# A change to a kernel

A Trainium2 kernel in raw Bass. Each change is traced through the code before it is run; then its result is given, and at the end why.

## The inputs

From the reference program:

~~~python
D_MODEL = 1024
BATCH = 1
SEQ = 256
DEPTH = 2
GRID_W = 64
CTX_LEN = 256
N_MIXERS = 2
N_SUB = 3
D_FF = 2816
MACARON_W = 0.5
NORM_EPS = 1e-6
GDN_DK = 128
GDN_DV = 128
GDN_HEADS = D_MODEL // GDN_DV
GDN_CONV = 5
GDN_CHUNK = 64
GDN_IN = 4 * D_MODEL + 4 * GDN_HEADS
DIFF_HD = 64
DIFF_VD = 2 * DIFF_HD
DIFF_HEADS = D_MODEL // DIFF_VD
DIFF_IN = 3 * D_MODEL
Q_BLOCK = 128
ROPE_BASE = 10000.0
N_GDN = (DEPTH + 1) // 2
N_DIFF = DEPTH // 2
kernel_name = 'hybrid_gdn_diffattn_macaron_dit'
F32 = jnp.float32
_drawn_inputs = setup_inputs
def setup_inputs(seed: int = 0) -> dict:
    key = jax.random.key(seed)
    ks = jax.random.split(key, 24)
    nrm = jax.random.normal
    D = D_MODEL
    dt = jnp.exp(jax.random.uniform(ks[12], (N_GDN, 2, GDN_HEADS), F32, math.log(1e-3), math.log(1e-1)))
    return {
        'x': nrm(ks[0], (BATCH, SEQ, D), F32),
        'c': nrm(ks[1], (BATCH, D), F32),
        'ctx': nrm(ks[2], (BATCH, CTX_LEN, D), F32),
        'c_ctx': nrm(ks[3], (D,), F32),
        'w_mod': nrm(ks[4], (DEPTH, D, N_SUB * 3 * D), F32) * (0.5 * D ** -0.5),
        'b_mod': nrm(ks[5], (DEPTH, N_SUB * 3 * D), F32) * 0.02,
        'norm_pre': 1.0 + 0.02 * nrm(ks[6], (DEPTH, N_SUB, D), F32),
        'norm_post': 1.0 + 0.02 * nrm(ks[7], (DEPTH, N_SUB, D), F32),
        'ffn_w_in': nrm(ks[8], (DEPTH, 2, D, 2 * D_FF), F32) * D ** -0.5,
        'ffn_w_out': nrm(ks[9], (DEPTH, 2, D_FF, D), F32) * D_FF ** -0.5,
        'gdn_w_in': nrm(ks[10], (N_GDN, D, GDN_IN), F32) * D ** -0.5,
        'gdn_conv': nrm(ks[11], (N_GDN, GDN_CONV, 3 * D), F32) * GDN_CONV ** -0.5,
        'gdn_A_log': jnp.log(jax.random.uniform(ks[13], (N_GDN, 2, GDN_HEADS), F32, 1.0, 16.0)),
        'gdn_dt_bias': dt + jnp.log(-jnp.expm1(-dt)),
        'gdn_o_gain': 1.0 + 0.02 * nrm(ks[14], (N_GDN, GDN_DV), F32),
        'gdn_w_out': nrm(ks[15], (N_GDN, D, D), F32) * D ** -0.5,
        'diff_w_in': nrm(ks[16], (N_DIFF, D, DIFF_IN), F32) * D ** -0.5,
        'diff_lambda': nrm(ks[17], (N_DIFF, 4, DIFF_HD), F32) * 0.1,
        'diff_subln': 1.0 + 0.02 * nrm(ks[18], (N_DIFF, DIFF_VD), F32),
        'diff_w_out': nrm(ks[19], (N_DIFF, D, D), F32) * D ** -0.5,
    }
def setup_inputs(seed=0):
    import zlib
    import numpy as np
    out = dict(_drawn_inputs(seed))
    spreads = {}
    factors = {'norm_pre': 4.066,
     'norm_post': 5.508,
     'gdn_o_gain': 8.0,
     'diff_lambda': 5.719,
     'diff_subln': 8.0}
    for name, (base, spread) in spreads.items():
        noise = np.random.default_rng([zlib.crc32(name.encode()), seed]).standard_normal(out[name].shape)
        drawn = base * np.exp(spread * noise) if base else spread * noise
        out[name] = __import__('jax').numpy.asarray(drawn.astype(out[name].dtype))
    for name, factor in factors.items():
        out[name] = (out[name] * factor).astype(out[name].dtype)
    return out
~~~

## The kernel

This version passes the check below. Parts that the changes do not touch are left out, as marked.

~~~python
import math
from contextlib import ExitStack, contextmanager
import numpy as np
import concourse.bass as bass
from concourse import mybir
F32 = mybir.dt.float32
ALU = mybir.AluOpType
ACT = mybir.ActivationFunctionType
AX_X = mybir.AxisListType.X
ds = bass.ds
P = 128
D = 1024
KC = D // P
LAT = 256
CTX = 256
TOK = CTX + LAT
DFF = 2816
FC = DFF // P
DEPTH = 2
NSUB = 3
HEADS = 8
# ... lines 22 to 32 left out
N_SMALL = 9
SLOTS = 4
UNIT = FC * P
MSLOTS = 4
# ... lines 37 to 43 stand in the diff
N_SUMS = 7
MOD_FIRST = 2
MOD_EARLY = [2, 3]
MOD_PE = 4
# ... lines 48 to 53 stand in the diff
    return 2 * n + (1 - v) if n < 5 else 10
def constant_blocks():
    i = np.arange(P)
    s, c = i[:, None], i[None, :]
# ... lines 58 to 83 left out
    at, places = 0, {}
# ... lines 85 to 88 left out
class Steps:
# ... lines 90 to 98 left out
    def loop(self, count, stride):
        with self.eng.Fori(0, count) as i:
            before = self.n
            self.i, self.stride = i, stride
            yield i
            assert self.n - before == stride, (self.n - before, stride)
        self.i, self.n = None, before + count * stride
SEMAPHORES = """
 consts_landed rows_landed ctx_landed x_landed lam_landed unit_started mod_taken
 rows_turned params_ready x_turned x_updated cond_ready banks_set pads_zeroed
 m_rows_copied m_turned m_ready m_scaled m_summed
 acc_done acc_freed silu_done scales_ready
# ... lines 111 to 116 stand in the diff
 conv_done
 ab_turned b_sigmoid a_abs a_exp g_ready G_summed G_exp head_closed
 qkv_ready qk_squared qk_summed sums_copied k_root g_fields gate_exp
 spread_done expg_done subtracted bounded decays_done with_beta m2_done incl_done intra_done qdec_done grams
# ... lines 121 to 129 left out
def hybrid_backbone(nc, x, c, ctx_in, c_ctx, w_mod, b_mod, norm_pre, norm_post, ffn_w_in, ffn_w_out,
# ... lines 131 to 141 left out
    with ExitStack() as ctx:
        def sb(name, shape):
            return ctx.enter_context(nc.sbuf_tensor(name, shape, F32))
        S = {name: ctx.enter_context(nc.semaphore(name)) for name in SEMAPHORES}
        w_landed = [ctx.enter_context(nc.semaphore(f"w_landed{i}")) for i in range(SLOTS)]
        m_landed = [ctx.enter_context(nc.semaphore(f"m_landed{i}")) for i in range(MSLOTS)]
        bank = ctx.enter_context(nc.psum_tensor("bank", [P, 8, 512], F32))
        cst = sb("cst", [P, n_const])
        xs = sb("xs", [P, KC, TOK])
        hs = sb("hs", [P, KC, TOK])
        big = sb("big", [P, 4 * KC, TOK])
# ... lines 153 to 159 left out
        post_scale = sb("post_scale", [P, len(SUBS), 2, KC])
# ... lines 161 to 168 left out
        ROOM = 7464
        room = sb("room", [P, ROOM])
# ... lines 171 to 184 left out
        flat_big = big[:, :, :].rearrange("p a b -> p (a b)")
        flat_hs = hs[:, :, :].rearrange("p a b -> p (a b)")
        carve = Carver(room, ROOM)
        sg = carve(2, TOK)
        sq = carve(2, TOK)
        ssq = carve(TOK)
# ... lines 191 to 193 left out
        t_last = carve(KC // 2, 2 * P)
        u2c = [sg[:, 0, b * LAT:(b + 1) * LAT] for b in range(2)]
        u4c = [sg[:, 1, b * LAT:(b + 1) * LAT] for b in range(2)]
        carve = Carver(cst[:, 2 * P:2 * P + 8 * LAT], 8 * LAT)
# ... lines 198 to 203 stand in the diff
        t4w = [carve(KC // 2, 2 * P), t_last]
        carve = Carver(room, ROOM)
        convp = carve(2, 2 * (LAT + 2 * PAD))
# ... lines 207 to 210 left out
        carve = Carver(mring[:, :, :].rearrange("p a b -> p (a b)"), MSLOTS * D)
        m2t = [carve(2, TOK), carve(2, TOK)]
        decay = [carve(2, TOK), carve(2, TOK)]
        carve = Carver(flat_hs, KC * TOK)
# ... lines 215 to 218 left out
        carve = Carver(room, ROOM)
# ... lines 220 to 241 left out
        carve = Carver(room, ROOM)
# ... lines 243 to 250 left out
        carve = Carver(flat_hs, KC * TOK)
# ... lines 252 to 288 left out
        cond_col = prm[:, names.index("cond"), :]
        side = [slice(CTX, TOK), slice(0, CTX)]
        block = ctx.enter_context(nc.Block())
        def slot(s, k, width):
            return ring[:, s % SLOTS, 0:k * width].rearrange("p (k n) -> p k n", k=k)
        def even(a):
            return a.rearrange("p (k two) n -> p k two n", two=2)[:, :, 0]
        def odd(a):
            return a.rearrange("p (k two) n -> p k two n", two=2)[:, :, 1]
# ... lines 298 to 303 stand in the diff
        @block.sync
        def _(sp):
            sp.dma_start(cst[:, 0:2 * P], consts[:, 0:2 * P]).then_inc(S["consts_landed"], 16)
# ... lines 307 to 318 left out
            for dst, src in small:
                sp.dma_start(dst, src).then_inc(S["rows_landed"], 16)
            sp.dma_start(x_in[:, 0:2, :], ctx_in[0].rearrange("(t p) d -> p t d", p=P)).then_inc(S["ctx_landed"], 16)
            sp.dma_start(x_in[:, 2:4, :], x[0].rearrange("(t p) d -> p t d", p=P)).then_inc(S["x_landed"], 16)
# ... lines 323 to 327 left out
            sp.wait_ge(S["mod_taken"], MSLOTS + 4)
            def load(w, unit, s, k, width, at, rows=P):
                sp.wait_ge(S["unit_started"], unit + 1)
                sp.dma_start(slot(s, k, width), w[:, ds(at, width)].rearrange("(k p) n -> p k n", p=rows)
                             ).then_inc(w_landed[s % SLOTS], 16)
            for n, (kind, l, j) in enumerate(SUBS):
                u = unit0[n]
                if kind == "ffn":
                    w_in, w_out = ffn_w_in[l, j // 2], ffn_w_out[l, j // 2]
                    with sp.Fori(0, FC // 4) as it:
                        for r in range(4):
                            load(w_in, u + it * 4 + r, u + r, KC, 256, it * 512 + (r // 2) * 256 + (r % 2) * DFF)
                    last = FC // 4 * 4
# ... lines 341 to 352 stand in the diff
                    uo = u
                    for i, at in enumerate(parts):
                        for r in range(4):
# ... lines 356 to 362 stand in the diff
                    for r in range(4):
                        load(w_out, uo + r, uo + r, KC, 256, r * 256)
            for t in range(2):
                sp.wait_ge(S["y_out_ready"], t + 1)
                sp.dma_start(out[0, t * P:(t + 1) * P, :], x_rows[:, t, :]).then_inc(S["out_landed"], 16)
            sp.wait_ge(S["out_landed"], 32)
        @block.gpsimd
        def _(pool):
# ... lines 371 to 380 left out
            for u in range(2 * HEADS):
# ... lines 382 to 384 left out
                nc.gpsimd.tensor_tensor(qk_sq[u % 4], big[:, u, :], big[:, u, :], ALU.mult).then_inc(S["qk_squared"], 1)
# ... lines 386 to 425 left out
        def _(pe):
            mm = nc.tensor.matmul
# ... lines 428 to 440 left out
            def mod_sum(i):
                pe.wait_ge(S["m_rows_copied"], i + 1)
                pe.wait_ge(S["m_scaled"], (i - MOD_PE + 1) * KC)
                pe.wait_ge(S["mod_taken"], (i + 1) * KC + MSLOTS)
                for q in range(4):
                    for v in range(2):
                        last = mm(bank[32 * q:32 * q + 2, 4, 0:256], one_of_two[:, 1 - v:3 - v],
                                  m_acc[:, v, q * 256:(q + 1) * 256], start=(v == 0), stop=(v == 1))
                last.then_inc(S["m_summed"], 1)
            def mod_turn(i):
                pe.wait_ge(S["m_rows_copied"], i + 2)
                turn(bank[:, 5, 0:P], mrow[:, 0:P], ident)
                turn(bank[:, 5, P:2 * P], mrow[:, P:2 * P], ident).then_inc(S["m_turned"], 1)
            def unit_wait(unit, s):
                s %= SLOTS
                pe.wait_ge(w_landed[s], (unit - s) * (16 // SLOTS) + 16)
# ... lines 457 to 466 left out
            def post_sum(e):
                pe.wait_ge(S["out_squared"], e * KC + KC)
                pe.wait_ge(S["ssq_added"], (e + 1) * (KC - 1))
                pe.wait_ge(S["x_updated"], KC + 4 * e)
                at = (e % 2) * LAT if e < 8 else LAT
                for t in range(2):
                    last = mm(bank[:, 6, t:t + 1], ssq[:, at + t * P:at + (t + 1) * P], ones[:, 0:1], start=True, stop=True)
                last.then_inc(S["post_sum"], 1)
            def pre_sum(p):
                pe.wait_ge(S["x_summed"], (p + 1) * 3)
                pe.wait_ge(S["h_scaled"], p * 4)
                for t in range(2):
                    for a in range(2):
                        last = mm(bank[:, 7, t:t + 1], ssx[:, a, t * P:(t + 1) * P], ones[:, 0:1], start=(a == 0), stop=(a == 1))
                last.then_inc(S["pre_sum"], 1)
            def post_spread(e):
                pe.wait_ge(S["post_recip"], e + 1)
                for t in range(2):
                    last = mm(bank[:, 6, LAT + t * P:LAT + (t + 1) * P], rt[:, 2 + t:3 + t].to_broadcast([P, P]), ident,
                              start=True, stop=True)
                last.then_inc(S["post_root"], 1)
            def pre_spread(p):
                pe.wait_ge(S["pre_recip"], p + 1)
                for t in range(2):
                    last = mm(bank[:, 7, LAT + t * P:LAT + (t + 1) * P], rt[:, 6 + t:7 + t].to_broadcast([P, P]), ident,
                              start=True, stop=True)
                last.then_inc(S["pre_root"], 1)
# ... lines 494 to 524 left out
            for n, (kind, l, j) in enumerate(SUBS):
# ... lines 526 to 557 left out
                if n in FAST:
# ... lines 559 to 578 left out
                    def ahead_p2(j, between=None):
# ... lines 580 to 582 left out
                        b21 = weights(u0 + j // 2 * 2)[1]
                        last = product(j, b21, j % 2, a12, False, need=(lambda k: between() if k == 1 else None) if between else None)
                        last.then_inc(S["prod2_done"], 1)
                    def pair(j, c, short=False, sum_of=None, turn_of=None):
                        jj, x, z = c % 2, c % 2, 3
                        b11, b21, b12, b22 = weights(u0 + c // 2 * 2)
                        made = w_before + (j - jj) * 2
# ... lines 590 to 625 left out
                    def last_two(j, c, freed):
                        jj, x, z = c % 2, c % 2, 3
                        b22 = weights(u0 + c // 2 * 2)[3]
                        pe.wait_ge(S["u4_copied"], before + j + 1)
                        pe.wait_ge(S["sums_made"], (fast + 1) * N_SUMS)
                        product(x, b22, jj, s4, False).then_inc(S["prod3_done"], 1)
                        pe.wait_ge(S["c22_added"], before + j + 1)
                        product(z, t4w[c // 2], jj, a22, False, first="unit_started" if freed else None).then_inc(S["prod4_done"], 1)
# ... lines 634 to 645 left out
                    if n:
                        pre_spread(p)
# ... lines 648 to 650 left out
                        pair(c, c, short=True, turn_of=MOD_EARLY[c // 2] if n == 0 and c % 2 else None)
                    with pe.Fori(0, (FC - AHEAD - 2) // 4) as it:
                        for c in range(4):
                            pair(it * 4 + (4 + c), c, sum_of=it * 1 + MOD_LOOP[n] if c == 3 else None)
# ... lines 655 to 684 stand in the diff
                        for v in range(2):
                            s = u0 + a + v
                            unit_wait(u0 + i * 2 + v, s)
                            for jj in range(2):
                                pe.wait_ge(S["acc_freed"], g0 + i * 4 + (4 if jj else 2))
                                w = slot(s, KC, 256)
                                for k in range(KC):
                                    if fresh and v == 0 and jj == 0:
                                        pe.wait_ge(S["h_ready"], pre_event(n, 0) * KC + k + 1)
                                    last = mm(bank[:, (g0 + 2 * v + jj) % 4, cols], w[:, k, jj * P:(jj + 1) * P],
                                              hs[:, k, side[0]], start=(k == 0), stop=(k == KC - 1))
                                    if k == 0 and jj == 0:
                                        last.then_inc(S["unit_started"], 1)
                                last.then_inc(S["acc_done"], 1)
# ... lines 699 to 704 left out
                    uo, go = u0 + FC, g0 + 2 * FC
                    def out_group(at, q, v, cols):
                        g = go + q
                        unit = uo + q
# ... lines 709 to 720 left out
                if kind == "gdn":
# ... lines 722 to 754 left out
                    def late_gate(i, half):
                        unit, g = uz + i // 2, gz + i
# ... lines 757 to 933 left out
                    def out_group(at, q, v, cols):
                        r = q // 2
                        unit_wait(uo + r, uo + r)
                        group(go + at * KC + q, go + q, slot(uo + r, KC, 256)[:, :, (q % 2) * P:(q % 2 + 1) * P],
                              lambda k: big[:, 2 * KC + k, cols], cols=LAT,
                              starts=(q == 0) if at == 0 else (q % 2 == 0 and q > 0))
                if kind == "diff":
# ... lines 941 to 948 left out
                    for part in range(2):
                        for r in range(4):
# ... lines 951 to 954 left out
                            for jj in range(2):
                                g = g0 + part * 8 + 2 * r + jj
                                rhs = (lambda k: hs[:, k, CTX:TOK]) if part == 1 else (lambda k: hs[:, k, :])
                                group(g, g, slot(ux, KC, 256)[:, :, jj * P:(jj + 1) * P], rhs,
                                      cols=LAT if part == 1 else TOK, starts=(jj == 0))
# ... lines 960 to 1000 left out
                    def square_sum(h):
                        of("attn_squared", h, 1, 1)
                        mm(bank[:, h % 2, LAT:2 * LAT], ones, rat[h % 2], start=True, stop=True).then_inc(S["attn_sum"], 1)
# ... lines 1004 to 1006 left out
                    pe.wait_ge(S["acc_freed"], g0 + 32 + 4)
# ... lines 1008 to 1018 left out
                    uo, go = u0 + 12, g0 + 32
                    def out_group(at, q, v, cols):
                        r = q // 2
# ... lines 1022 to 1040 stand in the diff
                    for q in range(KC):
                        out_group(0, q, 0, side[0])
                    e = post_event(n, 0)
                    post_sum(e)
                    post_spread(e)
                    pre_sum(pre_event(5, 0))
                    pre_spread(pre_event(5, 0))
                else:
# ... lines 1049 to 1054 left out
                    for q in range(KC):
# ... lines 1056 to 1059 left out
                        if q:
                            pe.wait_ge(S["acc_freed"], go + q + 4)
                            turn_row(hs, 5, q - 1)
                    post_sum(post_event(n, 0))
                    pe.wait_ge(S["acc_freed"], go + KC + 4)
# ... lines 1065 to 1067 left out
        def _(act):
# ... lines 1069 to 1076 left out
            def post_rooted(e):
                act.wait_ge(S["post_sum"], e + 1)
                fn(rt[:, 0:2], bank[:, 6, 0:2], ACT.Sqrt, bias=eps_col[:, 0:1], scale=1.0 / D).then_inc(S["post_rooted"], 1)
            def x_squares(p, v, js):
                for jx in js:
                    act.wait_ge(S["x_updated"], 4 * p + jx + 1)
                    if jx == 3:
                        act.wait_ge(S["x_summed"], p * 3 + 1)
                    fn(ssx if jx == 0 else xsq[jx % 2], xs[:, 2 * jx:2 * jx + 2, side[v]], ACT.Square
                       ).then_inc(S["x_squared"], 1)
            def pre_rooted(p):
                act.wait_ge(S["pre_sum"], p + 1)
                fn(rt[:, 4:6], bank[:, 7, 0:2], ACT.Sqrt, bias=eps_col[:, 0:1], scale=1.0 / D).then_inc(S["pre_rooted"], 1)
            def affine(n, v, ks):
                p, m = pre_event(n, v), SUBS[n][1] * 9 + SUBS[n][2] * 3
                act.wait_ge(S["m_ready"], m + 2)
                act.wait_ge(S["scales_ready"], 2 * n + 1)
                for k in ks:
                    act.wait_ge(S["h_scaled"], p * 4 + k // 2 + 1)
                    fn(hs[:, k, side[v]], hs[:, k, side[v]], ACT.Identity, bias=modv[:, m, v, k:k + 1],
                       scale=pre_scale[:, n, v, k:k + 1]).then_inc(S["h_ready"], 1)
# ... lines 1098 to 1107 left out
            for n, (kind, l, j) in enumerate(SUBS):
                g0 = group0[n]
                if n in FAST:
                    fast = FAST.index(n)
                    before, added = fast * FC, fast * (FC - AHEAD)
# ... lines 1113 to 1163 left out
                if kind == "gdn":
# ... lines 1165 to 1284 left out
                    go = g0 + 33
                if kind == "diff":
# ... lines 1287 to 1310 left out
                    def copy_a(h, ts):
                        for t in ts:
# ... lines 1313 to 1315 left out
                            fn(at_[:, :, t * P:(t + 1) * P], bank[:, 2 + t, :].rearrange("p (k q) -> p k q", k=NC),
                               ACT.Copy).then_inc(S["a_copied"], 1)
                    def leave(h):
# ... lines 1319 to 1322 left out
                        fn(rat[h % 2], bank[:, h % 2, 0:LAT], ACT.Square).then_inc(S["attn_squared"], 1)
# ... lines 1324 to 1337 left out
                        if more:
                            exps(h + 1, (2, 3))
                    root(HEADS - 1)
# ... lines 1341 to 1347 stand in the diff
                    fn(sq[:, q % 2, side[v]] if q else ssq[:, side[v]], bank[:, g % 4, 0:LAT], ACT.Square
                       ).then_inc(S["out_squared"], 1)
                    fn(hs[:, chunk, side[v]], bank[:, g % 4, 0:LAT], ACT.Copy, scale=post_scale[:, n, v, chunk:chunk + 1]
# ... lines 1351 to 1357 stand in the diff
                             6: lambda: affine(n + 1, 1, range(4, KC))}
                    for q in range(KC):
                        evacuate(0, q, 1)
# ... lines 1361 to 1385 left out
        def _(dve):
# ... lines 1387 to 1405 left out
            def mod_rows(i, summed=False):
                if summed:
                    dve.wait_ge(S["m_summed"], i - MOD_PE + 2)
                else:
                    dve.wait_ge(S["mod_taken"], i * KC + (MSLOTS + KC))
                v_.tensor_copy(mrow[:, :], bank[:, 4, 0:256]).then_inc(S["m_rows_copied"], 1)
            def mod_step(i, k):
# ... lines 1413 to 1427 left out
            def mod_columns(i, l):
# ... lines 1429 to 1435 left out
            def scales_pre(n):
                l, j = SUBS[n][1:]
                m, at = l * 9 + j * 3, l * 24 + j * KC
                dve.wait_ge(S["m_ready"], m + 2)
                v_.scalar_tensor_tensor(pre_scale[:, n], modv[:, m + 1], 1.0,
                                        norms_col[:, at:at + KC].unsqueeze(1).to_broadcast([P, 2, KC]), ALU.add, ALU.mult
                                        ).then_inc(S["scales_ready"], 1)
            def scales_post(n):
                kind, l, j = SUBS[n]
                m, at = l * 9 + j * 3, l * 24 + j * KC
                dve.wait_ge(S["m_ready"], m + 3)
                v_.scalar_tensor_tensor(post_scale[:, n], modv[:, m + 2], 0.5 if kind == "ffn" else 1.0,
                                        norms_col[:, 48 + at:48 + at + KC].unsqueeze(1).to_broadcast([P, 2, KC]), ALU.mult, ALU.mult
                                        ).then_inc(S["scales_ready"], 1)
            def post_recip(e):
                dve.wait_ge(S["post_rooted"], e + 1)
                v_.reciprocal(rt[:, 2:4], rt[:, 0:2]).then_inc(S["post_recip"], 1)
# ... lines 1453 to 1464 left out
            def x_sums(p, js):
                for jx in js:
                    dve.wait_ge(S["x_squared"], p * 4 + jx + 1)
                    if jx > 1:
                        dve.wait_ge(S["x_summed"], p * 3 + jx - 1)
                    v_.tensor_tensor(ssx, ssx, xsq[jx % 2], ALU.add).then_inc(S["x_summed"], 1)
            def pre_recip(p):
                dve.wait_ge(S["pre_rooted"], p + 1)
                v_.reciprocal(rt[:, 6:8], rt[:, 4:6]).then_inc(S["pre_recip"], 1)
            def h_scale(p, v):
                dve.wait_ge(S["pre_root"], p + 1)
                r = bank[:, 7, LAT:TOK].unsqueeze(1).to_broadcast([P, 2, LAT])
                for jx in range(4):
                    v_.tensor_tensor(hs[:, 2 * jx:2 * jx + 2, side[v]], xs[:, 2 * jx:2 * jx + 2, side[v]], r, ALU.mult
                                     ).then_inc(S["h_scaled"], 1)
# ... lines 1480 to 1530 left out
            for n, (kind, l, j) in enumerate(SUBS):
                g0 = group0[n]
                if n in FAST:
                    fast = FAST.index(n)
                    before, u0 = fast * FC, unit0[n]
# ... lines 1536 to 1557 left out
                    def pair(j, c, short=False, sums=True, mod=None, stepped=None, layer=0):
# ... lines 1559 to 1564 left out
                        sums = sums and c % 2 == 1
# ... lines 1566 to 1577 left out
                        if not short:
                            dve.wait_ge(S["p1_copied"], before + j + 1)
                            dve.wait_ge(S["prod2_done"], before + j + 1)
                            v_.tensor_tensor(c11[c], p1c[c], bank[:, (g0 + 2) % 4, 0:LAT], ALU.add).then_inc(S["c11_added"], 1)
# ... lines 1582 to 1589 left out
                        if stepped is not None:
                            for k in STEPS[c][1]:
                                mod_step(stepped, k)
                            if c == 3:
                                mod_columns(stepped, layer)
                    rows_sums(n)
                    for c in range(AHEAD):
                        pair(c, c, short=True, mod=MOD_EARLY[c // 2] if n == 0 and c % 2 else None)
                    with dve.Fori(0, (FC - AHEAD - 2) // 4) as it:
                        for c in range(4):
# ... lines 1600 to 1610 stand in the diff
                            dve.wait_ge(S["acc_done"], g0 + i * 4 + jj + 3)
                            dve.wait_ge(S["silu_done"], i * 2 + jj + 1)
                            v_.tensor_tensor(big[:, ds(i * 2 + jj, 1), 0:LAT], bank[:, (g0 + 2 + jj) % 4, 0:LAT].unsqueeze(1),
                                             sg[:, jj, 0:LAT].unsqueeze(1), ALU.mult).then_inc(S["acc_freed"], 2)
                    with dve.Fori(0, FC // 2) as i:
                        products(i)
                    go = g0 + 2 * FC
                if kind == "gdn":
                    v_.memset(convp, 0.0).then_inc(S["pads_zeroed"], 1)
                    def conv_chunk(i, q):
                        dve.wait_ge(S["acc_freed"], g0 + 4 + i * KC + q + (2 if i else 1))
# ... lines 1622 to 1662 left out
                    sums = bank[:, 4, 0:2 * HEADS * NC]
# ... lines 1664 to 1814 left out
                    go = g0 + 33
                if kind == "diff":
# ... lines 1817 to 1842 left out
                    def mix(h):
                        st, pr = stat[h % 2], probs[h % 2]
                        for t in range(2):
# ... lines 1846 to 1851 left out
                            v_.scalar_tensor_tensor(amix[:, t, :], pr[:, 2 * t + 1, :], st[:, 16 + t:17 + t], amix[:, t, :],
                                                    ALU.mult, ALU.add).then_inc(S["mixed_done"], 1)
# ... lines 1854 to 1856 left out
                    go = g0 + 32
                if kind != "ffn":
                    dve.wait_ge(S["head_closed"], HEADS + 1 if kind == "gdn" else 2 * HEADS + 2)
                def add_square(q, v):
                    e = post_event(n, v)
                    dve.wait_ge(S["out_squared"], e * KC + q + 1)
                    if q > 1:
# ... lines 1864 to 1885 stand in the diff
                        if q in chain:
                            chain[q]()
                elif n == 4:
                    for q in range(1, KC):
                        add_square(q, 0)
                else:
                    def copy_row(dst, at, k, done):
                        dve.wait_ge(S["xy_turned"], done)
# ... lines 1894 to 1905 left out
                    dve.wait_ge(S["post_recip"], e + 1)
# ... lines 1907 to 1912 left out
                def between(t):
                    if n + 1 in FAST:
                        weight_sum(FAST.index(n + 1), 0, 0, t)
# ... lines 1916 to 1929 left out
def kernel(**inputs):
# ... lines 1931 to 1936 left out
    for name in _INS:
        a = _np.ascontiguousarray(inputs[name])
        arrays[f"in_{name}"] = a
        args.append(nc.dram_tensor(f"in_{name}", a.shape, _mybir.dt.from_np(a.dtype), kind="ExternalInput").ap())
    consts = _np.concatenate(list(constant_blocks().values()), axis=1)
    arrays["in_consts"] = consts
    args.append(nc.dram_tensor("in_consts", consts.shape, _mybir.dt.from_np(consts.dtype), kind="ExternalInput").ap())
    args.append(nc.dram_tensor("out_0", (1, LAT, D), _mybir.dt.float32, kind="ExternalOutput").ap())
# ... lines 1945 to 1947 left out
~~~

## The check

Each version is built for the chip and then run in the instruction-level simulator with its race detector on. The run must end, and the outputs must be finite and agree with the reference within bounds. A version can fail by a data race, a semaphore race, a deadlock, NaN or inf, wrong values, a read of memory that it has not written, or a refusal by the build. The simulator fills memory that was never written with NaN and refuses most reads of bytes that still belong to an earlier tile.

## Change 1, to the kernel above

~~~diff
--- before.py
+++ after.py
@@ -37,7 +37,7 @@
 MVEC = DEPTH * NSUB * 3
 ROWS = {"norms": 96, "conv": 3 * KC * TAPS, "b_mod0": 72, "b_mod1": 72, "cond": 18}
 SUBS = [("ffn", 0, 0), ("gdn", 0, 1), ("ffn", 0, 2), ("ffn", 1, 0), ("diff", 1, 1), ("ffn", 1, 2)]
-UNITS = [FC + 12, 16 + 1 + 4, FC + 12, FC + 12, 12 + 4, FC + KC]
+UNITS = [FC + 2 * KC, 16 + 1 + 4, FC + 2 * KC, FC + 2 * KC, 12 + 4, FC + KC]
 GROUPS = [16, 33 + 16, 16, 16, 32 + KC, 2 * FC + KC]
 FAST = [0, 2, 3]
 AHEAD = 4
@@ -48,6 +48,8 @@
 MOD_LOOP = {0: 4, 2: 9, 3: 14}
 MOD_LATE = {0: 8, 2: 13}
 STEPS = [((0,), (1, 2)), ((3,), (4,)), ((5,), (6, 7)), ((), ())]
+LATE_STEPS = {1: ((0,), (1, 2)), 2: ((3,), (4, 5)), 4: ((6,), (7,))}
+SIDES = 2 * KC // 2
 def post_event(n, v):
     return 2 * n + (1 - v) if n < 4 else n + 4
 def pre_event(n, v):
@@ -111,6 +113,8 @@
  prod1_done prod2_done prod3_done prod4_done prod5_done prod6_done prod7_done
  p1_copied u2_copied u4_copied gate1_done gate2_done
  c11_added c21_added c22_added act1_done act2_done sums_made w_sums_made
+ out1_done out2_done out3_done out4_done out5_done out6_done out7_done
+ o1_copied o2_copied o4_copied y12_copied y11_added y21_added y22_added o_sums_made o_weights_made
  out_squared ssq_added post_sum post_rooted post_recip post_root y_scaled
  x_squared x_summed pre_sum pre_rooted pre_recip pre_root h_scaled h_ready
  act_steps dve_steps
@@ -198,6 +202,13 @@
         p1c = [carve(LAT) for _ in range(AHEAD)]
         c11 = [carve(LAT) for _ in range(AHEAD)]
         m_acc = mring[:, 2:4, :]
+        carve = Carver(cst[:, 2 * P:2 * P + 8 * LAT], 8 * LAT)
+        o1c, o2c, o4c = [carve(P), carve(P)], [carve(P), carve(P)], [carve(P), carve(P)]
+        FH = FC // 2
+        carve = Carver(flat_big[:, FC * TOK:4 * KC * TOK], (4 * KC - FC) * TOK)
+        side_s = [[carve(FH, P), carve(FH, P), carve(FH, P)]]
+        carve = Carver(room[:, 6 * TOK:ROOM], ROOM - 6 * TOK)
+        side_s.append([carve(FH, P), carve(FH, P), carve(FH, P)])
         carve = Carver(flat_big[:, FC * TOK:4 * KC * TOK], (4 * KC - FC) * TOK)
         t1w = [carve(KC // 2, 2 * P) for _ in range(2)]
         t2w = [carve(KC // 2, 2 * P) for _ in range(2)]
@@ -298,6 +309,13 @@
         a11, a12 = even(hs[:, :, 0:CTX]), odd(hs[:, :, 0:CTX])
         a21, a22 = even(hs[:, :, CTX:TOK]), odd(hs[:, :, CTX:TOK])
         s3 = a21
+        def out_inputs(at):
+            one, two = side[1 - at].start, side[1 - at].start + P
+            return (even(big[:, 0:FC, one:one + P]), odd(big[:, 0:FC, one:one + P]),
+                    even(big[:, 0:FC, two:two + P]), odd(big[:, 0:FC, two:two + P]))
+        def out_weights(u):
+            second, first = slot(u, FC, P), slot(u + 1, FC, P)
+            return even(first), odd(first), even(second), odd(second)
         def weights(u):
             gate, up = slot(u, KC, 256), slot(u + 1, KC, 256)
             return even(gate), odd(gate), even(up), odd(up)
@@ -341,12 +359,10 @@
                     for r in range(2):
                         load(w_in, u + last + r, u + last + r, KC, 256, (FC - 2) * P + r * DFF)
                     uo = u + FC
-                    with sp.Fori(0, KC // 4) as it:
-                        for r in range(4):
-                            load(w_out, uo + it * 4 + r, uo + r, FC, P, it * 512 + r * P)
-                    if n < 4:
-                        for r in range(4):
-                            load(w_out, uo + KC + r, uo + KC + r, FC, P, r * P)
+                    for at in range(2 if n in FAST else 1):
+                        with sp.Fori(0, KC // 4) as it:
+                            for r in range(4):
+                                load(w_out, uo + at * KC + it * 4 + r, uo + r, FC, P, it * 512 + r * P)
                 else:
                     w_in, w_out = (gdn_w_in[0], gdn_w_out[0]) if kind == "gdn" else (diff_w_in[0], diff_w_out[0])
                     parts = [0, D, 2 * D, 3 * D] if kind == "gdn" else [D, 0, 2 * D]
@@ -356,7 +372,7 @@
                             load(w_in, uo, uo, KC, 256, at + r * 256)
                             uo += 1
                         if kind == "gdn" and i == 0:
-                            sp.wait_ge(S["act2_done"], FC)
+                            sp.wait_ge(S["y21_added"], SIDES)
                             sp.dma_start(cst[:, 2 * P:], consts[:, 2 * P:]).then_inc(S["consts_landed"], 16)
                             load(w_in, uo, uo, KC, 4 * HEADS, 4 * D)
                             uo += 1
@@ -655,30 +671,57 @@
                     pair(FC - 2, 0)
                     pair(FC - 1, 1)
                     last_two(FC - 1, 1, freed=False)
-                    uo, go = u0 + FC, g0
-                    def out_group(at, q, v, cols):
-                        g = go + at * KC + q
-                        r = at * 4 + q
-                        if at:
-                            starts, unit = q > 0, uo + r
+                    uo, go, made_o = u0 + FC, g0, fast * SIDES
+                    def out_product(p, b, w, rhs, start, done, frees=False):
+                        for k in range(FH):
+                            last = mm(bank[:, (go + b) % 4, 0:P], w[:, k, :], rhs[:, k, :], start=start and k == 0,
+                                      stop=(k == FH - 1), skip_group_check=True)
+                            if k == 0 and frees:
+                                last.then_inc(S["unit_started"], 1)
+                        last.then_inc(S[done], 1)
+                    def out_first(p):
+                        at, done = p // (KC // 2), made_o + p
+                        b11 = out_weights(uo + 2 * p)[0]
+                        unit_wait(uo + 2 * p + 1, uo + 2 * p + 1)
+                        if p == 0:
+                            pe.wait_ge(S["act1_done"], before + FC)
+                        if p == KC // 2:
+                            pe.wait_ge(S["act2_done"], before + FC)
+                        if p > 1:
+                            pe.wait_ge(S["y12_copied"], done - 1)
+                        out_product(p, p % 2, b11, out_inputs(at)[0], True, "out1_done", frees=(p == 0))
+                    def out_last_two(p):
+                        at, done = p // (KC // 2), made_o + p
+                        b22, t4 = out_weights(uo + 2 * p)[3], out_weights(uo + 2 * p)[1]
+                        pe.wait_ge(S["o4_copied"], done + 1)
+                        pe.wait_ge(S["o_sums_made"], (2 * fast + at) * 4 + 4)
+                        out_product(p, p % 2, b22, side_s[at][2], False, "out3_done")
+                        pe.wait_ge(S["y22_added"], done + 1)
+                        pe.wait_ge(S["o_weights_made"], done * 4 + 3)
+                        out_product(p, 3, t4, out_inputs(at)[3], False, "out4_done", frees=True)
+                    def out_rest(p, between=None):
+                        at, done = p // (KC // 2), made_o + p
+                        t12, b21, t3, b22 = out_weights(uo + 2 * p)
+                        a11, a12, s3_, a22 = out_inputs(at)
+                        sums = (2 * fast + at) * 4
+                        if p:
+                            pe.wait_ge(S["y11_added"], done)
+                        out_product(p, 2, b21, a12, True, "out2_done", frees=(p > 0))
+                        pe.wait_ge(S["o1_copied"], done + 1)
+                        pe.wait_ge(S["o_sums_made"], sums + 2)
+                        pe.wait_ge(S["o_weights_made"], done * 4 + 2)
+                        out_product(p, p % 2, t12, side_s[at][1], False, "out6_done")
+                        if p:
+                            pe.wait_ge(S["y21_added"], done)
                         else:
-                            starts, unit = q < 5, uo + q
-                        unit_wait(unit, unit)
-                        pe.wait_ge(S["acc_freed"], g + 1)
-                        if at == 0 and q == 0:
-                            pe.wait_ge(S["act1_done"], before + FC - 1)
-                        if at == 0 and q == 3:
                             pe.wait_ge(S["c21_added"], before + FC)
-                        if at == 1 and q == 0:
-                            pe.wait_ge(S["act2_done"], before + FC)
-                        w = slot(unit, FC, P)
-                        for k in range(FC):
-                            if at == 0 and q == 0 and k == FC - 1:
-                                pe.wait_ge(S["act1_done"], before + FC)
-                            last = mm(bank[:, g % 4, 0:LAT], w[:, k, :], big[:, k, cols], start=(k == 0), stop=(k == FC - 1))
-                            if k == 0 and starts:
-                                last.then_inc(S["unit_started"], 1)
-                        last.then_inc(S["acc_done"], 1)
+                        pe.wait_ge(S["o_sums_made"], sums + 3)
+                        out_product(p, 3, t3, s3_, True, "out7_done")
+                        if between is not None:
+                            between()
+                        pe.wait_ge(S["o2_copied"], done + 1)
+                        pe.wait_ge(S["o_weights_made"], done * 4 + 4)
+                        out_product(p, p % 2, t12, side_s[at][0], False, "out5_done")
                 if n == 5:
                     cols = slice(0, LAT)
                     def pair(i, a, fresh=False):
@@ -1022,19 +1065,29 @@
                         unit_wait(uo + r, uo + r)
                         group(go + q, go + q, slot(uo + r, KC, 256)[:, :, (q % 2) * P:(q % 2 + 1) * P],
                               lambda k: big[:, 3 * KC + k, 0:LAT], cols=LAT, starts=(q % 2 == 0))
-                if n < 4:
+                if n in FAST:
+                    e, ahead = post_event(n, 1), pre_event(n + 1, 1)
+                    for p in range(SIDES + 1):
+                        if p < SIDES:
+                            out_first(p)
+                        if p == 5:
+                            if n in MOD_LATE:
+                                mod_sum(MOD_LATE[n])
+                            post_spread(e)
+                        if p == 6 and n in MOD_LATE:
+                            mod_turn(MOD_LATE[n])
+                        if p == 7:
+                            pre_spread(ahead)
+                        if p:
+                            out_last_two(p - 1)
+                        if p < SIDES:
+                            out_rest(p, {4: lambda: post_sum(e), 6: lambda: pre_sum(ahead)}.get(p))
+                elif n < 4:
                     e, p = post_event(n, 1), pre_event(n + 1, 1)
                     chain = {0: lambda: post_sum(e), 1: lambda: post_spread(e), 4: lambda: pre_sum(p), 5: lambda: pre_spread(p)}
-                    def mods(s):
-                        if n in MOD_LATE and s == 6:
-                            mod_sum(MOD_LATE[n])
-                        if n in MOD_LATE and s == 8:
-                            mod_turn(MOD_LATE[n])
                     for q in range(KC):
-                        mods(q)
                         out_group(0, q, 1, side[1])
                     for q in range(KC):
-                        mods(KC + q)
                         out_group(1, q, 0, side[0])
                         chain.get(q, nothing)()
                 elif n == 4:
@@ -1341,7 +1394,7 @@
                     go = g0 + 32
                 def evacuate(at, q, v):
                     g, e = go + at * KC + q, post_event(n, v)
-                    chunk = (4 + q) % KC if at and kind == "ffn" else q
+                    chunk = q
                     act.wait_ge(S["acc_done"], g + 1)
                     if q > 2:
                         act.wait_ge(S["ssq_added"], e * (KC - 1) + q - 2)
@@ -1351,7 +1404,60 @@
                        ).then_inc(S["acc_freed"], 1)
                 nc.scalar.preload_act_table(ACT.Sqrt)
                 act.wait_ge(S["scales_ready"], 2 * n + 2)
-                if n < 4:
+                if n in FAST:
+                    e, ahead, made_o = post_event(n, 1), pre_event(n + 1, 1), FAST.index(n) * SIDES
+                    def out_bank(p):
+                        return bank[:, (go + p % 2) % 4, 0:P]
+                    def squared(p, q):
+                        v = 1 - p // (KC // 2)
+                        ev = post_event(n, v)
+                        if q > 2:
+                            act.wait_ge(S["ssq_added"], ev * (KC - 1) + q - 2)
+                        fn(sq[:, q % 2, side[v]] if q else ssq[:, side[v]], hs[:, q, side[v]], ACT.Square
+                           ).then_inc(S["out_squared"], 1)
+                        last = fn(hs[:, q, side[v]], hs[:, q, side[v]], ACT.Copy, scale=post_scale[:, n, v, q:q + 1])
+                        if p == SIDES - 2 and q % 2 == 0:
+                            last.then_inc(S["acc_freed"], 13)
+                        if p == SIDES - 1:
+                            last.then_inc(S["acc_freed"], 2 if q % 2 else 1)
+                    for p in range(SIDES + 1):
+                        done = made_o + p
+                        if p < SIDES:
+                            act.wait_ge(S["out1_done"], done + 1)
+                            if p > 1:
+                                act.wait_ge(S["y11_added"], done - 1)
+                            fn(o1c[p % 2], out_bank(p), ACT.Copy).then_inc(S["o1_copied"], 1)
+                        if p == 6:
+                            x_squares(ahead, 1, (2, 3))
+                        if p:
+                            v, r = 1 - (p - 1) // (KC // 2), (p - 1) % (KC // 2)
+                            act.wait_ge(S["out3_done"], done)
+                            fn(hs[:, 2 * r, side[v].start:side[v].start + P], out_bank(p - 1), ACT.Copy).then_inc(S["y12_copied"], 1)
+                            act.wait_ge(S["y12_copied"], done)
+                            act.wait_ge(S["y22_added"], done)
+                            squared(p - 1, 2 * r)
+                            act.wait_ge(S["y21_added"], done)
+                            squared(p - 1, 2 * r + 1)
+                        if p < SIDES:
+                            act.wait_ge(S["out6_done"], done + 1)
+                            if p > 1:
+                                act.wait_ge(S["y21_added"], done - 1)
+                            fn(o2c[p % 2], out_bank(p), ACT.Copy).then_inc(S["o2_copied"], 1)
+                            if p == 4:
+                                post_rooted(e)
+                            if p == 6:
+                                pre_rooted(ahead)
+                            if p == 7:
+                                affine(n + 1, 1, range(0, 4))
+                            act.wait_ge(S["out5_done"], done + 1)
+                            if p > 1:
+                                act.wait_ge(S["y22_added"], done - 1)
+                            fn(o4c[p % 2], out_bank(p), ACT.Copy).then_inc(S["o4_copied"], 1)
+                        if p == 5:
+                            x_squares(ahead, 1, (0, 1))
+                        if p == 7:
+                            affine(n + 1, 1, range(4, KC))
+                elif n < 4:
                     e, p = post_event(n, 1), pre_event(n + 1, 1)
                     chain = {0: lambda: post_rooted(e), 2: lambda: x_squares(p, 1, (0, 1)), 3: lambda: x_squares(p, 1, (2, 3)),
                              4: lambda: pre_rooted(p), 5: lambda: affine(n + 1, 1, range(0, 4)),
@@ -1600,11 +1706,82 @@
                             pair(it * 4 + (4 + c), c, stepped=it * 1 + MOD_LOOP[n], layer=MOD_LOOP[n] // 9)
                     pair(FC - 2, 0, sums=False)
                     pair(FC - 1, 1, sums=False)
+                    uo, go, made_o = u0 + FC, g0, fast * SIDES
+                    def out_landed(unit):
+                        s = unit % SLOTS
+                        dve.wait_ge(w_landed[s], (unit - s) * (16 // SLOTS) + 16)
+                    def out_weight_3(p):
+                        b11, b21, b12, b22 = out_weights(uo + 2 * p)
+                        out_landed(uo + 2 * p)
+                        v_.tensor_tensor(b12, b22, b12, ALU.subtract).then_inc(S["o_weights_made"], 1)
+                    def out_weight_2(p):
+                        b11, b21, t3, b22 = out_weights(uo + 2 * p)
+                        dve.wait_ge(S["out1_done"], made_o + p + 1)
+                        out_landed(uo + 2 * p + 1)
+                        dve.wait_ge(S["o_weights_made"], 4 * (made_o + p) + 1)
+                        v_.tensor_tensor(b11, t3, b11, ALU.add).then_inc(S["o_weights_made"], 1)
+                    def out_weight_4(p):
+                        t2, b21, t3, b22 = out_weights(uo + 2 * p)
+                        dve.wait_ge(S["out2_done"], made_o + p + 1)
+                        dve.wait_ge(S["o_weights_made"], 4 * (made_o + p) + 2)
+                        v_.tensor_tensor(b21, b21, t2, ALU.subtract).then_inc(S["o_weights_made"], 1)
+                    def out_weight_1(p):
+                        t2, t4, t3, b22 = out_weights(uo + 2 * p)
+                        dve.wait_ge(S["out6_done"], made_o + p + 1)
+                        dve.wait_ge(S["o_weights_made"], 4 * (made_o + p) + 3)
+                        v_.tensor_tensor(t2, b22, t2, ALU.subtract).then_inc(S["o_weights_made"], 1)
+                    def out_sums(at, which):
+                        a11, a12, a21, a22 = out_inputs(at)
+                        s1_, s2_, s4_ = side_s[at]
+                        made = (2 * fast + at) * 4
+                        for t in which:
+                            if t:
+                                dve.wait_ge(S["o_sums_made"], made + t)
+                            elif at:
+                                dve.wait_ge(S["act2_done"], before + FC)
+                            else:
+                                dve.wait_ge(S["act1_done"], before + FC)
+                            if t == 0:
+                                last = v_.tensor_tensor(s1_, a21, a22, ALU.add)
+                            if t == 1:
+                                last = v_.tensor_tensor(s2_, s1_, a11, ALU.subtract)
+                            if t == 2:
+                                last = v_.tensor_tensor(a21, a11, a21, ALU.subtract)
+                            if t == 3:
+                                last = v_.tensor_tensor(s4_, a12, s2_, ALU.subtract)
+                            last.then_inc(S["o_sums_made"], 1)
+                    def out_at(p, second):
+                        start = side[1 - p // (KC // 2)].start + (P if second else 0)
+                        return slice(start, start + P)
+                    def add_y22(p):
+                        dve.wait_ge(S["o4_copied"], made_o + p + 1)
+                        dve.wait_ge(S["out7_done"], made_o + p + 1)
+                        v_.tensor_tensor(hs[:, 2 * (p % (KC // 2)), out_at(p, True)], o4c[p % 2], bank[:, (go + 3) % 4, 0:P], ALU.add
+                                         ).then_inc(S["y22_added"], 1)
+                    def add_y21(p):
+                        dve.wait_ge(S["o2_copied"], made_o + p + 1)
+                        dve.wait_ge(S["out4_done"], made_o + p + 1)
+                        v_.tensor_tensor(hs[:, 2 * (p % (KC // 2)) + 1, out_at(p, True)], o2c[p % 2], bank[:, (go + 3) % 4, 0:P], ALU.add
+                                         ).then_inc(S["y21_added"], 1)
+                    def add_y11(p):
+                        dve.wait_ge(S["o1_copied"], made_o + p + 1)
+                        dve.wait_ge(S["out2_done"], made_o + p + 1)
+                        v_.tensor_tensor(hs[:, 2 * (p % (KC // 2)) + 1, out_at(p, False)], o1c[p % 2], bank[:, (go + 2) % 4, 0:P], ALU.add
+                                         ).then_inc(S["y11_added"], 1)
+                    scales_post(n)
+                    scales_pre(n + 1)
+                    out_weight_3(0)
                     add_c22(FC - 1, 1)
                     product_1(FC - 1, 1)
+                    out_sums(0, (0, 1))
                     add_c21(FC - 1, 1)
+                    out_weight_2(0)
                     product_2(FC - 1, 1)
-                    go = g0
+                    out_sums(0, (2,))
+                    out_weight_4(0)
+                    out_weight_1(0)
+                    add_y11(0)
+                    out_sums(0, (3,))
                 if n == 5:
                     def products(i):
                         for jj in range(2):
@@ -1864,22 +2041,57 @@
                         dve.wait_ge(S["ssq_added"], e * (KC - 1) + q - 1)
                     v_.tensor_tensor(ssq[:, side[v]], ssq[:, side[v]], sq[:, q % 2, side[v]], ALU.add
                                      ).then_inc(S["ssq_added"], 1)
-                scales_post(n)
-                if n < 5:
-                    scales_pre(n + 1)
-                if n < 4:
+                if n not in FAST:
+                    scales_post(n)
+                    if n < 5:
+                        scales_pre(n + 1)
+                if n in FAST:
+                    e, ahead = post_event(n, 1), pre_event(n + 1, 1)
+                    def late_steps(p, part):
+                        if n in MOD_LATE and p in LATE_STEPS:
+                            for k in LATE_STEPS[p][part]:
+                                mod_step(MOD_LATE[n], k)
+                    for p in range(1, SIDES + 1):
+                        v, r = 1 - (p - 1) // (KC // 2), (p - 1) % (KC // 2)
+                        add_y22(p - 1)
+                        if p < SIDES:
+                            out_weight_3(p)
+                            out_weight_2(p)
+                        if p == 3:
+                            out_sums(1, (0, 1))
+                        if p == 5:
+                            if n in MOD_LATE:
+                                mod_rows(MOD_LATE[n], summed=True)
+                            update(e, 1)
+                        if p == 6:
+                            x_sums(ahead, (1, 2, 3))
+                            if n in MOD_LATE:
+                                mod_columns(MOD_LATE[n], MOD_LATE[n] // 9)
+                        if p == 7:
+                            h_scale(ahead, 1)
+                        late_steps(p, 0)
+                        add_y21(p - 1)
+                        if r:
+                            add_square(2 * r, v)
+                        if p < SIDES:
+                            add_y11(p)
+                            out_weight_4(p)
+                        add_square(2 * r + 1, v)
+                        if p < SIDES:
+                            out_weight_1(p)
+                        if p == 3:
+                            out_sums(1, (2, 3))
+                        late_steps(p, 1)
+                        if p == 4:
+                            post_recip(e)
+                        if p == 6:
+                            pre_recip(ahead)
+                elif n < 4:
                     e, p = post_event(n, 1), pre_event(n + 1, 1)
                     chain = {1: lambda: update(e, 1), 2: lambda: x_sums(p, (1,)), 3: lambda: x_sums(p, (2, 3)),
                              4: lambda: pre_recip(p), 5: lambda: h_scale(p, 1)}
                     for q in range(1, KC):
                         add_square(q, 1)
-                        if n in MOD_LATE and q < 5:
-                            mod_step(MOD_LATE[n], 2 * q - 2)
-                            mod_step(MOD_LATE[n], 2 * q - 1)
-                        if n in MOD_LATE and q == 6:
-                            mod_rows(MOD_LATE[n], summed=True)
-                        if n in MOD_LATE and q == 7:
-                            mod_columns(MOD_LATE[n], MOD_LATE[n] // 9)
                     post_recip(e)
                     for q in range(1, KC):
                         add_square(q, 0)
~~~

### Trace

1. The diff, in order.
- UNITS for the three FAST layers goes from FC+12=34 to FC+16=38. LATE_STEPS and SIDES=8 are new.
- Sixteen semaphores are added: out1..7_done, o1/o2/o4_copied, y12_copied, y11/y21/y22_added and two counters.
- o1c/o2c/o4c are carved in cst, side_s[0] in flat_big, side_s[1] in room.
- out_inputs and out_weights give 2x2 views. SP loads w_out twice for FAST layers. The consts reload waits on y21_added.
- PE output groups become seven products in banks go..go+3, columns 0:P.
- ACT gets copies, squares and in-place scaling, with acc_freed steps 13, 1, 2.
- DVE gets weight sums, input sums, y adds and an earlier scales_post/scales_pre.

2. Algebra. Unit uo+2p holds output chunk 2p ("second"), unit uo+2p+1 holds chunk 2p+1 ("first"). The weights become T3=b22-b12, T2=T3+b11, -T4=b21-T2 and T1=b22-T2. The sums are S1=a21+a22, S2=S1-a11, S3=a11-a21 and S4=a12-S2. Bank p%2 accumulates P1, +P6 (copied as U2), +P5 (copied as U4), +P3, which is C12. Bank 3 holds P7, read for C22=U4+P7, then takes -P4, so C21=U2+P7-P4. Bank 2 gives C11=P1+P2. C12 and C22 go to hs chunk 2r, C11 and C21 to 2r+1, with the halves of C22, C11 and C21 placed by `out_at` and C12's by ACT's own slice. The values are right.

3. PSUM accumulation. `start=True` falls only on out1, out2 and out7, each in its own bank. The Trainium skill says `first_mm` clears the bits of one bank only and that a synchronised mid-group read is allowed. The later products therefore add as meant.

4. Bank reuse. out1(p) waits y12_copied >= made_o+p-1, so p=2 waits for y12(0). out6 waits o1_copied, out5 waits o2_copied, out3 waits o4_copied. out2(p) waits y11_added made_o+p, and out7(p) waits y21_added made_o+p. out4 waits y22_added before touching bank 3. For p=0, act1_done at before+FC and `c21_added` cover the old readers. No collision shows.

5. Weight ring: can a slot be overwritten early? Increments are 1 (out_first(0)), 8 (out4) and 7 (out2 for p>0), which makes 16, matching 8+8 loads and UNITS. 38 and 34 are both 2 mod 4, so slot phase is unchanged. By the old convention, starting unit w frees unit w-1's slot. out_first(0) frees uo-1, for load uo+3. out4(0) at k=0 frees unit uo, whose b22 was last read by out3(0), just before on PE; DVE's read was in weight_1(0), required by out5(0). out2(1) frees uo+1, whose T4 was read by out4(0). In a middle trip, weight_3(4) needs uo+8, freed by out4(2) in trip 3. The last, out4(7), frees uo+14. DVE waits `out_landed` for each unit, while PE reaches the second one through o_weights_made. This holds.

6. Weight sums in place. weight_2 overwrites b11 after out1_done; weight_4 overwrites b21 after out2_done; weight_1 overwrites T2 after out6_done, and weight_4's own read precedes it through the counter. PE's reads of T2 (out6), -T4 (out4) and T1 (out5) wait count +2, +3 and +4. out7 reads T3 after +2 was already met.

7. Space. The six o-buffers take 768 of 2048 columns, over p1c[0..2] by the visible carve order; their last readers precede act1_done. side_s needs 3*11*128=4224 columns: flat_big offers 10*512=5120 and room 7464-3072=4392. Both fit.
In flat_big, s1 and s2 (0..2816) lie over t1w and t2w. act1_done needs P5 and P6, so those are spent. s4 (2816..4224) overlaps t4w[0] at 4096, read by the final prod4. `out_sums(0, (3,))` follows add_y11(0), which waits out2_done(0), later on PE than prod4. That overlap is ordered.

8. room from 6*TOK=3072: sg, sq and ssq take 2560. ssx and xsq are declared in left-out lines 191 to 193. If xsq lay past 3072, `x_squares(ahead, 1, (0, 1))` at p=5 would hit side_s[1], live until p=7. ssx of 512 would end exactly at 3072, which fits the chosen start, but where xsq stands is not printed. t_last is read only in pairs with c//2=1, long before p=3.

9. Start-up deadlock? DVE: weight_3(0), c22, product_1, S1 and S2, c21, weight_2(0) (needs out1(0), which needs only act1 and the load), product_2, S3, weight_4 (out2), weight_1 (out6), y11(0), S4. PE: out1, out2, out6 (o1_copied, S2, T2), out7 (c21, S3), out5 (T1). No cycle: out6 needs nothing that stands after weight_2 on DVE.

10. Trip 4: PE stops at post_sum between out7(4) and out5(4), needing all eight squares and seven adds. ACT does squared(3,6) and squared(3,7) before out6(4). DVE does add_square(7) after weight_4(4), which needs only out2(4). post_rooted follows o2 copy, and post_recip ends DVE's trip. Trip 5: mod_sum needs eight mod steps; LATE_STEPS gives 3+3+2=8 by trip 4. post_spread then feeds update(e,1). Trip 6: pre_sum needs x_sums; ACT's jx=3 square needs the first sum, which needs squares 0 and 1 from the end of ACT's trip 5. mod_columns needs mod_turn, issued after out_first(6). Trip 7: pre_spread precedes h_scale, then affine. All progress.

11. acc_freed: 13 at p=6 q=4, 1 at p=7 q=6, 2 at q=7, total 16. With the group wait of g+1, the next layer gets bank 0 after y12(6), bank 1 after y12(7), and banks 2 and 3 after y21(7). Does update wait on acc_freed? Its body is left out; a wait for half the groups at p=5 would block, but no printed line shows one.

12. ACT's odd square reads hs written by y11 while waiting only y21_added. y11 stands earlier on DVE; the skill calls that queue strict FIFO and holds the next op's start until the pipe empties, so y21's completion follows y11's. The scaled Copy without an increment is likewise followed on ACT by post_rooted, which leads through post_recip and post_root towards update.

13. Scales moved early: n=0 needs m_ready 3 then 5, and mods 0..7 are made by the end of the loop. n=2 needs 9 and 11, met by MOD_LATE 8 and loop 9..12. n=3 needs 12 and 14, met by 13. scales_ready order is unchanged. The consts reload at y21_added 8 follows out4(7), so also y22(7); y11(7) precedes on DVE.

14. Forecast: counts, banks, slots and algebra close. The riskiest new access is s4 over t4w[0], closed by add_y11's wait on `out2_done`. What remains is unseen: the place of xsq and update's waits. A pass is expected.

Verdict before the run: it passes the check (chance of passing: 77 in 100).

### Result

The version deadlocked.

~~~text
DeadlockException: Deadlock detected!
simulate(): machine quiescent with 68 timeline(s) still parked — deadlock:
  core 0 I-11710: parked on SemWait { wait: SyncWait { sync_type: semaphore, id: 120, ant_name: Some("acc_freed"), wait_mode: sem_ge_imm, wait_value: Some(21), wait_reg: None }, receive_overhead_ns: 7 }
  core 0 I-208: parked on SemWait { wait: SyncWait { sync_type: semaphore, id: 105, ant_name: Some("unit_started"), wait_mode: sem_ge_imm, wait_value: Some(44), wait_reg: None }, receive_overhead_ns: 0 }
[cut]
~~~

## Trying a fix

SP is parked on `unit_started` 44. Layer 0 now has 38 units, so that is the load of unit 43, which likely needs unit 40 started. The other line waits for `acc_freed` 21. Layer 0's 13 + 1 + 2 = 16, with a likely initial 4, give 20, so the first gdn group, 16, is never freed. Its reader likely waits, as `evacuate` does, for `acc_done` g + 1 = 17. The old `out_group` raised `acc_done` once per group, 16 per FAST layer. The change deleted it, and `out_product` raises only out1_done to out7_done, while `GROUPS` still counts 16. The repair must supply 16 increments on PE in each of the three FAST layers. Two matmuls of every out4 product, over eight p, give them in PE's order, without touching the increments on the first and last matmul.

~~~diff
--- before.py
+++ after.py
@@ -679,4 +679,6 @@
                             if k == 0 and frees:
                                 last.then_inc(S["unit_started"], 1)
+                            if k in (1, 2) and done == "out4_done":
+                                last.then_inc(S["acc_done"], 1)
                         last.then_inc(S[done], 1)
                     def out_first(p):
~~~

Eight out4 products with two increments each restore 16 per FAST layer, so the first gdn wait again means group 16. FH is 11, so k 1 and 2 meet neither the first nor the last matmul and no instruction gets two increments. Every increment stays on PE, after those that earlier waits counted. Layer 0 appears to have run through; the left-out place of xsq, and races first shown in layers 2 and 3, are the remaining risk. A pass is likelier than not. Chance of passing: 77 in 100.

The patched version passed the check.

The pass confirms that the missing `acc_done` increments caused the deadlock; it was not run on a chip. The patch cures the fault and gives up nothing printed. The first try's "raises only out1_done to out7_done" is false: `out_product` also has `last.then_inc(S["unit_started"], 1)`. The gdn reader, the head start of 4 and the claim that unit 43 needs unit 40 started rest on left-out lines; the first try inferred them. The pass also shows no fault from xsq's place or in layers 2 and 3.

## Why change 1 failed

A running semaphore is awaited by its total, so a layer must raise it by as much as the later waits assume. The rule comes from the code: `evacuate` has `act.wait_ge(S["acc_done"], g + 1)`, and g counts on from `GROUPS`. Before the change, `last.then_inc(S["acc_done"], 1)` at the end of each group in the old `out_group` kept the two in step.

The code settles the chip: a wait on a semaphore that nobody raises to the awaited value hangs there too (not run).

The trace in hindsight. Step 11 is where the count was missed. It summed `acc_freed`, "total 16", and gave the next layer its banks, but never summed the partner `acc_done`. Step 1 said "PE output groups become seven products" without listing the increment that the removed `out_group` carried. Step 14's "counts … close" is therefore false.

One reason in step 12 is also too strong. It rests y11's completion before y21's partly on the DVE pipe emptying, but the Trainium skill's VectorE page says that the gap is not a data-visibility fence and that an instruction which is not held starts earlier; the strict FIFO queue, which the step also names, carries the conclusion. The patched version keeps that order unchanged, so it did not cause this result; the pass settles nothing about the chip.

To carry over. When a rewrite replaces a block that raised a running semaphore, recount every semaphore the old block incremented against the absolute waits of the later layers, not only the semaphores the new block uses.
